# A change to a kernel

A Trainium2 kernel in raw Bass. Each change is traced through the code before it is run; then its result is given, and at the end why.

## The inputs

From the reference program:

~~~python
D_MODEL = 1024
BATCH = 1
SEQ = 1024
DEPTH = 1
DEC_BATCH = 8
DEC_SEQ = 8
PAST_LEN = 256
PAGE_SIZE = 128
POOL_WIDTH = D_MODEL // 4
SGU_WIDTH = D_MODEL // 4
ATT_WIDTH = D_MODEL // 2
MIX_WIDTH = POOL_WIDTH + SGU_WIDTH + ATT_WIDTH
POOL_WINDOWS = (2, 4, 8, 16)
POOL_GROUPS = len(POOL_WINDOWS)
POOL_GROUP_DIM = POOL_WIDTH // POOL_GROUPS
POOL_WMAX = max(POOL_WINDOWS)
POOL_BUF = POOL_WMAX - 1
SGU_GROUPS = 4
SGU_GROUP_DIM = SGU_WIDTH // SGU_GROUPS
SGU_CHUNK = 128
N_HEADS = 8
HEAD_DIM = ATT_WIDTH // N_HEADS
N_KV = 2
REP = N_HEADS // N_KV
N_BRANCH = 3
CMP_BLOCK = 32
CMP_HIDDEN = 2 * HEAD_DIM
SEL_BLOCK = 64
CMP_PER_SEL = SEL_BLOCK // CMP_BLOCK
N_SEL = 16
WINDOW = 512
Q_BLOCK = 128
FORCED_SCORE = 1e4
IN_WIDTH = POOL_WIDTH + 2 * SGU_WIDTH + ATT_WIDTH + N_BRANCH * 2 * N_KV * HEAD_DIM + N_HEADS * N_BRANCH
N_BUCKETS = 32
REL_MAX_DIST = 128
N_EXPERTS = 16
N_GROUPS = 4
EXPERTS_PER_GROUP = N_EXPERTS // N_GROUPS
TOP_K = 2
D_EXPERT = 512
LN_EPS = 1e-5
~~~

The reference program's inputs, by name, type and shape:

~~~text
x_prompt: float32 [1, 1024, 1024]
x_sample: float32 [8, 8, 1024]
cache_cmp_kv: float32 [1, 20, 128, 2, 2, 64]
cache_sel_kv: float32 [1, 20, 128, 2, 2, 64]
state_win_kv: float32 [1, 8, 256, 2, 2, 64]
state_pool: float32 [1, 8, 15, 256]
page_table: int32 [8, 2]
c_prompt: float32 [1, 1024]
c_sample: float32 [8, 1024]
w_in: float32 [1, 1024, 2072]
w_out: float32 [1, 1024, 1024]
pool_w: float32 [1, 4, 64, 64]
pool_scale: float32 [1, 256]
sgu_ln_g: float32 [1, 256]
sgu_ln_b: float32 [1, 256]
sgu_w: float32 [1, 4, 128, 128]
sgu_b: float32 [1, 4, 128]
cmp_pe: float32 [1, 2, 32, 64]
cmp_w1: float32 [1, 2, 2048, 128]
cmp_w2: float32 [1, 2, 128, 64]
rel_bias: float32 [32, 8]
w_mod: float32 [1, 1024, 6144]
b_mod: float32 [1, 6144]
ln_g: float32 [1, 2, 1024]
ln_b: float32 [1, 2, 1024]
router_w: float32 [1024, 16]
router_b: float32 [16]
moe_w_gate: float32 [1, 16, 1024, 512]
moe_w_up: float32 [1, 16, 1024, 512]
moe_w_down: float32 [1, 16, 512, 1024]
~~~

## The kernel

This version passes the check below. Parts that the changes do not touch are left out, as marked.

~~~python
import math
from contextlib import ExitStack
import numpy as np
import concourse.bass as bass
from concourse import mybir
F32, F32R, BF16, I32 = mybir.dt.float32, mybir.dt.float32r, mybir.dt.bfloat16, mybir.dt.int32
ALU, ACT, AX = mybir.AluOpType, mybir.ActivationFunctionType, mybir.AxisListType
P = 128
D = 1024
KT = D // P
SEQ, NB, JS = 1024, 8, 8
NS = NB * JS
NP_TILES = SEQ // P
NT = NP_TILES + 1
# ... lines 15 to 32 left out
NE, DE, MB = 16, 512, 128
# ... lines 34 to 59 left out
X1_ = L_ + 3 * PART
def keep_busy(c, pe, bank, count):
    for _ in range(count):
        pe.transpose(c.bank(bank)[:, 0:P], c.ident, c.ident)
def tile_rows(i):
    return P if i < NP_TILES else NS
def bucket(dist):
    n = np.maximum(dist, 0)
    half = NBUCK // 2
    nf = np.maximum(n, 1).astype(np.float32)
    large = half + (np.log(nf / np.float32(half)) / np.float32(math.log(128 / half)) * np.float32(NBUCK - half)).astype(np.int32)
    return np.where(n < half, n, np.minimum(large, NBUCK - 1))
def constants():
    c = {}
    r = np.arange(P)
    ident = np.eye(P)
    c["ident"] = ident
    dist = 1023 - np.arange(TABW)
    oh = np.zeros((NBUCK + 1, TABW))
    ok = dist >= 0
    oh[bucket(dist)[ok], np.arange(TABW)[ok]] = 1
    oh[NBUCK, ~ok] = 1
    c["onehot"] = oh
    tril = (r[:, None] <= r[None, :]).astype(float)
    s = np.arange(P) % NS
    blk = np.zeros((P, NS))
    blk[:NS] = (s[:NS, None] // JS == s[None, :NS] // JS)
    rep = np.zeros((P, NS))
    rep[:JS] = np.arange(JS)[:, None] == np.arange(NS)[None, :] % JS
    c["cph1"] = np.concatenate((tril, blk, rep), 1)
    share = np.zeros((P, 2, 16))
    for g, w in enumerate(WINDOWS):
        share[HD * (g % 2):HD * (g % 2) + HD, g // 2, :] = 1 / np.minimum(w, np.arange(16) + 1)
    c["share"] = share.reshape(P, 32)
    b4, rr, jj = r // 32, r % 32 // JS, r % JS
    selg = np.zeros((P, 2, P))
    for half in range(2):
        selg[(4 * half + b4) * JS + jj, half, r] = 1
    rowm = np.zeros((P, 2, NH, 3))
    for g in range(2):
        rowm[r, g, 4 * g + rr, :] = 1
    mine = np.zeros((P, 2, NB, JS))
    for half in range(2):
        mine[r, half, 4 * half + b4, :] = 1
    c["cph2"] = np.concatenate([a.reshape(P, -1) for a in (selg, rowm, mine, (1 - mine) * NEG)], 1)
    c["cph3"] = np.where(r[None, :] <= r[:, None], NEG, 0.0)
    strict = (r[:, None] < r[None, :]).astype(float)
    cols = [np.tile(NE - np.arange(NE), (P, 1)), np.tile(4 - np.arange(4), (P, 1)),
            np.tile(np.append(-1, MB * np.arange(1, 9)), (P, 1)), strict,
            np.tile(MB * (np.arange(NE)[:, None] > np.arange(NE)[None, :]).reshape(1, -1), (P, 1)),
            np.tile(r, (P, 1)), np.tile(P * np.arange(NT), (P, 1)), r[:, None]]
    c["cph4"] = np.concatenate(cols, 1)
    return {k: np.ascontiguousarray(v, np.float32) for k, v in c.items()}
CONST_SHAPES = {"ident": (P, P), "onehot": (NBUCK + 1, TABW), "cph1": (P, P + 2 * NS), "share": (P, 32),
                "cph2": (P, 2 * P + 48 + 4 * NS), "cph3": (P, P),
                "cph4": (P, NE + 4 + 9 + P + NE * NE + P + NT + 1)}
class Chip:
    pass
def allocate(c, drop, *tensors):
    for _ in range(drop):
        c.stacks.pop().close()
    c.stacks.append(ExitStack())
    return [c.stacks[-1].enter_context(c.nc.sbuf_tensor(name, [P, n], kind)) for name, n, kind in tensors]
def memory_mixer(c):
    c.h_hi, c.h_lo, c.b_parts, gap, c.l_parts = allocate(
        c, 0, ("h_hi", HALF_H, F32R), ("h_lo", HALF_H, F32R), ("b_parts", 2 * KT * 408, F32R),
        ("gap", KT * TOK - 2 * KT * 408, F32), ("l_parts", NH * D, F32R))
    c.low, = allocate(c, 1, ("low", L_, F32))
    c.high, = allocate(c, 0, ("high", ZR_ - L_, F32))
    c.top, = allocate(c, 0, ("top", END_ - ZR_, F32))
def memory_attention(c):
    c.score_parts, = allocate(c, 1, ("score_parts", 4 * SEQ + 2 * D, F32R))
def memory_output(c):
    c.wo_parts, c.mix_parts, c.high = allocate(
        c, 2, ("wo_parts", 2 * KT * D, F32R), ("mix_parts", 4 * D, F32R), ("high_2", 5 * D + P, F32))
def memory_routing(c):
    c.raw, c.work = allocate(c, 2, ("raw", 3 * PART, F32), ("work", 2 * D + 2 * DE, F32))
    c.w_hi, c.w_lo01 = allocate(c, 0, ("w_hi", 4 * PART, F32R), ("w_lo01", 2 * PART, F32R))
    c.scratch, c.scratch_16 = allocate(c, 0, ("scratch", 7168, F32), ("scratch_16", 4608, BF16))
def memory_experts(c):
# ... lines 140 to 146 stand in the diff
    c.keep = ctx.enter_context(nc.sbuf_tensor("keep", [P, KEEP], F32))
    c.psum = ctx.enter_context(nc.psum_tensor("psum", [P, 8 * 512], F32))
    c.sem = lambda name: ctx.enter_context(nc.semaphore(name))
    c.early = []
    def early_sem(name):
        c.early.append(nc.alloc_semaphore(name))
        return c.early[-1]
    c.early_sem = early_sem
    def view(off, *dims):
        n = 1
        for d in dims:
            n *= d
        at, home = (0, c.low) if off < L_ else (L_, c.high) if off < ZR_ else (ZR_, c.top)
        a = home[:, off - at:off - at + n]
        names = "abcd"[:len(dims)]
        if len(dims) == 1:
            return a
        lhs = " ".join(names)
        return a.rearrange(f"p ({lhs}) -> p {lhs}", **{k: d for k, d in zip(names, dims)})
    c.view = view
    c.bank = lambda b, n=512: c.psum[:, b * 512:b * 512 + n]
    keep = c.keep
    c.ident = keep[:, 0:P]
    c.gates = keep[:, P:P + 216].rearrange("p (a b) -> p a b", a=NT)
    c.xw = keep[:, P + 216:P + 234].rearrange("p (a b) -> p a b", a=NT)
    c.misc = keep[:, P + 234:KEEP]
    c.page = ctx.enter_context(nc.sbuf_tensor("page", [1, NB * NPAGE], I32))
    c.dest_i = ctx.enter_context(nc.sbuf_tensor("dest_i", [P, NT, 2], I32))
    c.dest_y = ctx.enter_context(nc.sbuf_tensor("dest_y", [P, NT, 2], I32))
    c.ids_i = ctx.enter_context(nc.sbuf_tensor("ids_i", [P, MAX_SLOTS + 1], I32))
    c.id_now = ctx.enter_context(nc.sbuf_tensor("id_now", [P, 1], I32))
    c.slot_e = ctx.enter_context(nc.sbuf_tensor("slot_e", [1, MAX_SLOTS], I32))
    c.start_e = ctx.enter_context(nc.sbuf_tensor("start_e", [1, NE + 1], I32))
    c.stacks = []
    memory_mixer(c)
    c.mod_d = nc.dram_tensor("mod_d", (9, 6 * D), F32).ap()
    c.tab_d = nc.dram_tensor("tab_d", (NH, TROWS, TABW), F32).ap()
    c.h2_d = nc.dram_tensor("h2_d", (TOK, D), F32).ap()
    c.y_d = nc.dram_tensor("y_d", ((MAX_SLOTS + 2) * MB, D), F32).ap()
    c.x1_d = nc.dram_tensor("x1_d", (TOK, D), F32).ap()
    c.mix = view(MIX_, KT, TOK)
    c.bias, c.bias_c = view(BIAS_, NH, NEAR), view(L_, NH, NC_P)
    c.qT = view(QT_, 4, TOK)
    c.k_raw, c.k_sample, c.k_first = view(KT_, 2, SEQ), view(KT_ + 2 * SEQ, 2, NS), view(K0_, 2, P)
    c.vs = view(VS_, NT, 2, 2, HD)
    c.modw = [view(W_ + 4 * D * n, 4, D) for n in range(4)] + [view(ZR_, 4, D)]
    c.modb = view(ZR_ + 4 * D, 6, MQ)
    c.cT = view(ZR_ + 4 * D + 6 * MQ, KT, 32)
    c.ln1_g = view(ZR_ + 4 * D + 7 * MQ, MQ)
    c.ln1_b = c.modb[:, 0, :]
    c.page_nat = [view(ZR_ + 512 * b, 2, 4, HD) for b in range(NB)]
    c.page_nat_in = [early_sem(f"page_nat_in{b}") for b in range(NB)]
    c.pe_n, c.pe_in = c.misc[:, 144:272], early_sem("pe_in")
    o = W_ + 2 * KT * 2 * 2 * (NC_P + NC_S * NB)
    c.cmp_w1 = view(o, 2, CB // 2, P)
    c.cmp_w2 = view(o + 4096, 2, HD)
    c.cmp_rows = [view(KVR_ + 512 * n, 2, 4, HD) for n in range(4)]
    c.cw_in = early_sem("cw_in")
    c.cmp_rows_in = [early_sem(f"cmp_rows_in{n}") for n in range(4)]
    c.modT = c.misc[:, 0:144].rearrange("p (a b) -> p a b", a=2 * KT)
    c.modw_in = [c.sem(f"modw_in{s}") for s in range(5)]
    c.modb_in, c.mod_half_done = c.sem("modb_in"), c.sem("mod_half_done")
    c.mods_ready, c.mods_out = c.sem("mods_ready"), c.sem("mods_out")
    c.fold_step, c.ln1_in = early_sem("fold_step"), early_sem("ln1_in")
    c.w_in_in = [early_sem(f"w_in_in{n}") for n in range(6)]
    c.out_done, c.cph_in = c.sem("out_done"), c.sem("cph_in")
    c.out_total = 0
    c.raw_in, c.lo_done, c.reloads = [[c.sem(f"raw_in{p}_{h}") for h in range(2)] for p in range(3)], [c.sem(f"lo_done{p}") for p in range(3)], c.sem("reloads")
    o = 0
    c.pool_w = view(S1_, 2, HD); o += 2 * HD
    c.pool_sc = view(S1_ + o, 2); o += 2
    c.sgu_wT = view(S1_ + o, 4, P); o += 4 * P
    c.sgu_wS = view(S1_ + o, 4, NS); o += 4 * NS
    c.sgu_b = view(S1_ + o, 2, P); o += 2 * P
    c.lnv_g = view(S1_ + o, PW)
    c.lnv_b = view(S1_ + o + PW, PW)
    c.p_last, c.p_new = c.lnv_g, c.lnv_b; o += 2 * PW
    c.pbuf = view(S1_ + o, PW); o += PW
    c.st = view(S1_ + o, 24); o += 24
    c.vn = [view(S1_ + o + PW * s, PW) for s in range(2)]
# ... lines 227 to 252 left out
def mod_vector(c, dve, v):
# ... lines 254 to 259 left out
    if v == 4:
# ... lines 261 to 263 left out
        shift, scale, offset = c.modb[:, 3, :], c.ln1_g, c.ln1_b
# ... lines 265 to 267 left out
        ins = dve.tensor_tensor(m, m, scale, ALU.mult)
    ins.then_inc(c.mods_ready, 1)
def mod_bias_load(c, pool, first, count):
    for q in range(4):
        src = bass.AP(tensor=c.t["b_mod"].tensor, offset=first * D + MQ * q, ap=[[0, 9], [D, count], [1, MQ]])
        pool.dma_start(c.modb[32 * q:32 * q + 9, first:first + count, :], src).then_inc(c.modb_in, 16)
# ... lines 274 to 301 left out
def weight_unit(c, u):
    for st, units in enumerate((A_UNITS, B_UNITS, C_UNITS)):
        n = u - FIRST_UNIT[st]
        if n < units:
            ks = slice(n * KT // units, (n + 1) * KT // units)
            return c.w_raw[st][:, ks, :], [a[:, ks, :] for a in c.w_parts[st]]
# ... lines 308 to 312 left out
def block_projection(c):
    nc, t, sem = c.nc, c.t, c.early_sem
    smp = NP_TILES
# ... lines 316 to 329 left out
    stats, mv, rstd = c.st[:, 0:6], c.st[:, 8:10], c.st[:, 12:13]
# ... lines 331 to 336 left out
    (xT_ready, hx_act, hx_dve, h_hi, h_lo, w_hi, w_lo, z_ready, z_act, z_dve, kT_ready, kT_evac, st_ready, sqrt_done,
     vn_ready, sg_ready, sg_evac, link) = (sem(n) for n in (
# ... lines 339 to 353 left out
    with nc.Block() as block:
        @block.sync
        def _(sp):
            w_src = t["w_in"][0].rearrange("(k p) n -> p k n", p=P)
            def load_x(i):
# ... lines 359 to 361 left out
                src = t["x_prompt"][0, i * P:(i + 1) * P, :] if i < smp else t["x_sample"].rearrange("b j d -> (b j) d")
# ... lines 363 to 432 left out
        def _(pool):
            def store_a(i):
                T, s = tile_rows(i), i % 2
                pool.wait_ge(z_act, i + 1)
                for name, br, at in (("cmp", 0, 0), ("sel", 1, 2 * P)):
                    if i < smp:
# ... lines 439 to 443 left out
            def store_b(i):
# ... lines 445 to 447 left out
                if i < smp:
# ... lines 449 to 452 left out
                if 4 <= i < smp:
# ... lines 454 to 457 left out
                if i == smp:
# ... lines 459 to 477 left out
            pool.dma_start(t["o_sgu_s"][0].rearrange("b j w -> (b j) w"), c.vn[smp % 2][0:NS, :]).then_inc(sgv_out, 16)
# ... lines 479 to 493 left out
        def _(pe):
# ... lines 495 to 540 left out
            def natural(n):
                st, i = n // NT, n % NT
# ... lines 543 to 545 left out
                hi, lo = c.w_parts[st]
                units = (A_UNITS, B_UNITS, C_UNITS)[st]
                for k in range(KT):
                    if n == 0 and k == 4:
                        transposes(1)
                    if st == 0 and k % 4 == 0:
                        pe.wait_ge(h_lo, 2 * i + 1 + k // 4)
                    if i == 0 and k * units % KT == 0:
                        pe.wait_ge(w_lo, FIRST_UNIT[st] + k * units // KT + 1)
                    for left, right in ((0, hi), (0, lo), (1, hi)):
                        mm = pe.matmul(stage_bank(n)[0:T, 0:WIDTHS[st]], h_parts[left][:, k, at:at + T], right[:, k, :],
                                       start=(k == 0 and left == 0 and right is hi), stop=(k == KT - 1 and left == 1))
                mm.then_inc(z_ready, 1)
            def keys(n):
                st, i = n // NT, n % NT
# ... lines 561 to 564 left out
                src = kv_b[i % 2] if st else kv_a[i % 2][:, 2 * P:]
                pe.transpose(c.bank(6)[:, 0:T], src[0:T, :], c.ident[0:T, 0:T]).then_inc(kT_ready, 1)
            def gating(i):
# ... lines 568 to 573 left out
                w = c.sgu_wT if i < smp else c.sgu_wS
# ... lines 575 to 639 left out
            for n in range(3 * NT):
                st, i = n // NT, n % NT
                natural(n)
                if st == 0 and i + 2 < NT:
# ... lines 644 to 646 left out
                if st == 2 and i >= 1:
# ... lines 648 to 650 left out
            for n in range(N_GROUPS_T):
                group(n)
                if n == 0:
                    gating(smp)
# ... lines 655 to 666 left out
        def _(act):
# ... lines 668 to 684 left out
            def h_part(i):
# ... lines 686 to 690 left out
                if i < smp:
                    for k in range(4):
                        a = act.activation(h[:, k, :], c.bank(2 * (i % 2))[:, k * P:(k + 1) * P], ACT.Identity,
                                           bias=c.modT[:, k, 0:1], scale=c.modT[:, KT + k, 0:1])
# ... lines 695 to 717 left out
            for n in range(2 * NT):
                st, i = n // NT, n % NT
# ... lines 720 to 722 left out
                if st == 0:
# ... lines 724 to 753 left out
            for n in range(N_GROUPS_T):
                if n >= 2:
                    for j, w in enumerate(CUTS):
# ... lines 757 to 761 left out
                        else:
                            act.activation(c.qT[:, n - 4, toks], piece_bank(pc)[:, 0:w], ACT.Identity, scale=SCALE)\
# ... lines 764 to 776 left out
        def _(dve):
            links = [0]
            def linked(ins):
                links[0] += 1
                ins.then_inc(link, 1)
                dve.wait_ge(link, links[0])
# ... lines 783 to 786 left out
            def h_values(i):
# ... lines 788 to 791 left out
                if i < smp:
# ... lines 793 to 797 left out
                for half in range(2):
# ... lines 799 to 801 left out
                    scale, shift = (c.modT[:, KT * v + 4 * half:KT * v + 4 * half + 4, 1:9].unsqueeze(3).to_broadcast([P, 4, NB, JS])
                                    for v in (1, 0))
                    linked(dve.tensor_tensor(dst, src, scale, ALU.mult))
# ... lines 805 to 812 left out
            def keys_out(n):
                st, i = n // NT, n % NT
                T = tile_rows(i)
                dve.wait_ge(kT_ready, n + 1)
                dst = c.k_first[:, st, :] if i == 0 else c.k_raw[:, st, i * P:i * P + T] if i < smp else c.k_sample[:, st, :]
                dve.tensor_copy(dst, c.bank(6)[:, 0:T]).then_inc(kT_evac, 1)
            def gated(i):
# ... lines 820 to 822 left out
                if i < smp:
# ... lines 824 to 828 left out
            def normed(i):
                n = 2 * NT + i
                T = tile_rows(i)
                z, vn = stage_bank(n)[0:T, 0:PW], c.vn[i % 2][0:T, :]
                dve.wait_ge(z_ready, n + 1)
                linked(dve.bn_stats(stats[0:T, :], z))
                linked(dve.bn_aggr(mv[0:T, :], stats[0:T, :]))
                dve.tensor_scalar(mv[0:T, 1:2], mv[0:T, 1:2], EPS, None, ALU.add).then_inc(st_ready, 1)
                dve.wait_ge(sqrt_done, i + 1)
                linked(dve.reciprocal(rstd[0:T, :], rstd[0:T, :]))
                if i >= 2:
                    dve.wait_ge(sg_ready, i - 1)
                dve.tensor_scalar(vn, z, mv[0:T, 0:1], rstd[0:T, :], ALU.subtract, ALU.mult).then_inc(z_dve, 1)
                dve.wait_ge(z_dve, i + 1)
                if i == 0:
                    dve.wait_ge(small_in, 16 * 11)
                linked(dve.tensor_tensor(vn, vn, c.lnv_g[0:T, :], ALU.mult))
                dve.tensor_tensor(vn, vn, c.lnv_b[0:T, :], ALU.add).then_inc(vn_ready, 1)
# ... lines 847 to 916 left out
            for n in range(2 * NT):
                st, i = n // NT, n % NT
                if st == 0 and i + 2 < NT:
# ... lines 920 to 924 left out
                if st == 0 and 3 <= i < 3 + B_UNITS:
                    part_low(FIRST_UNIT[1] + i - 3)
                if st == 1 and i in (3, 4):
                    part_low(FIRST_UNIT[2] + i - 3)
                if st == 1 and i == 5:
                    mod_vector(c, dve, 2)
            for i in range(NT):
                normed(i)
# ... lines 933 to 942 left out
            for n in range(N_GROUPS_T):
                if n == 0:
                    mod_vector(c, dve, 5)
                    gated(smp)
# ... lines 947 to 1072 left out
def block_prompt_attention(c):
    nc, t, sem = c.nc, c.t, c.sem
# ... lines 1075 to 1112 left out
    (s_ps, s_ev, e_ev, t_ps, r_dve, r_act, v_ps, o_ev, cs_ev, ce_ev, cn_ev, cf_ev, wide, window_set, link, zero_set) = (
        sem(n) for n in ("ps_ps", "ps_ev", "pexp_ev", "pt_ps", "pr_dve", "pr_act", "pv_ps", "po_ev", "cs_ev", "ce_ev",
                         "cn_ev", "cf_ev", "cf_wide", "window_set", "p_link", "pc_zero"))
# ... lines 1116 to 1156 left out
    def key_groups(n):
        return [(br, 2 * (n - first) + m) for br, first in first_key_step.items() if first <= n < first + 2 for m in range(2)]
    out_step = place["sample", 5] + 6
    for n in range(N + 4):
# ... lines 1161 to 1172 left out
        if is_last_pair(n - 3):
            turn_number(("scale", prompt_at(n - 3) // 4), True)
# ... lines 1175 to 1194 left out
    with nc.Block() as block:
        @block.sync
        def _(sp):
# ... lines 1198 to 1209 left out
            first = (NE + 2) * MB
            sp.dma_start(c.y_d[first:].rearrange("(n p) d -> p n d", p=P),
                         c.view(BIAS_, D).unsqueeze(1).to_broadcast([P, MAX_SLOTS - NE, D])).then_inc(unused_out, 16)
            sp.dma_start(t["o_y_p"][0], row_broadcast(t["ln_b"], D, D, SEQ)).then_inc(filled, 16)
# ... lines 1214 to 1222 left out
        def _(pe):
# ... lines 1224 to 1336 left out
            def sample_out():
# ... lines 1338 to 1366 left out
            def scale_turn(b):
                what = ("scale", b)
# ... lines 1369 to 1374 left out
            for n in range(N + 4):
# ... lines 1376 to 1400 left out
                if n == out_step:
                    sample_out()
# ... lines 1403 to 1407 left out
        def _(pool):
# ... lines 1409 to 1417 left out
            for b in range(2 * NP_TILES):
                pool.wait_ge(cf_ev, b + 1)
                if b >= 2:
                    pool.wait_ge(t_ps, number["scale", b - 2] + 1)
                pool.tensor_copy(cf_wide[b % 2], cf[b % 2].unsqueeze(2).to_broadcast([P, NH, HD])).then_inc(wide, 1)
        @block.scalar
        def _(act):
            def exponentials(n):
# ... lines 1426 to 1434 left out
                for g in range(2):
                    act.wait_ge(s_ev, 2 * (first_piece[n + 1] - 1) + g + 1)
                    x = pb[n % 3][:, g, 0:w]
                    act.activation(x, x, ACT.Exp, bias=mx[:, at + g:at + g + 1], scale=-1.0, accum_out=sums[g]).then_inc(e_ev, 1)
            def key_high(part):
                br, half = part // 2, part % 2
# ... lines 1441 to 1476 left out
            for n in range(N + 5):
# ... lines 1478 to 1483 left out
                if is_last_pair(n - 4):
                    b = prompt_at(n - 4) // 4
                    what = ("scale", b)
# ... lines 1487 to 1506 left out
        def _(dve):
            links = [0]
            def linked(ins):
                links[0] += 1
                ins.then_inc(link, 1)
                dve.wait_ge(link, links[0])
# ... lines 1513 to 1557 left out
            def branch_result(b):
                i, br = TILE_ORDER[b // 2], b % 2
                dve.wait_ge(r_act, act_upto[number["scale", b] + 1])
# ... lines 1561 to 1633 left out
            def sample_out():
# ... lines 1635 to 1644 left out
            def key_low(part):
                br, half = part // 2, part % 2
                dve.wait_ge(k_hi_set, part + 1)
# ... lines 1648 to 1663 left out
            for n in range(N + 5):
# ... lines 1665 to 1693 left out
                if n == out_step:
                    sample_out()
# ... lines 1696 to 1707 left out
def block_output(c):
    nc, t, sem = c.nc, c.t, c.sem
    o = W_ + KT * D
    g1, scale2, shift2, lng, lnb, t0, t2_even, squares = (c.view(o + D * n, D) for n in range(8))
    t2 = [t2_even, c.view(W_, D)]
    scale2s, shift2s = (c.view(L_ + D * n, D) for n in (0, 1))
    st = c.view(o + 8 * D, 24)
    g1s = squares
# ... lines 1716 to 1725 left out
    total, less, less32, var, rstd, eps = (st[:, 4 * n:4 * n + 1] for n in range(6))
# ... lines 1727 to 1729 left out
    (o_ps, o_ev, mean_ready, var_ready, x1_ready, h2_ready, t_ps, t_ev, r_ps, r_ev, link) = (
        sem(n) for n in ("oo_ps", "oo_ev", "o_mean", "o_var", "x1_ready", "h2_ready", "ot_ps", "ot_ev", "r_ps", "r_ev", "o_link"))
    wo_hi, wo_lo, mix_hi, mix_lo, squared, eps_set = (sem(n) for n in ("wo_hi", "wo_lo", "mix_hi", "mix_lo", "o_squared", "o_eps"))
    p_ev, s_ps, pick_set = sem("o_parts"), sem("o_sums"), sem("o_pick")
    smp = NP_TILES
    tiles = (smp,) + tuple(range(smp))
    with nc.Block() as block:
        @block.sync
        def _(sp):
# ... lines 1739 to 1741 left out
            def load_x(s):
                i = tiles[s]
                T = tile_rows(i)
                src = t["x_prompt"][0, i * P:(i + 1) * P, :] if i < smp else t["x_sample"].rearrange("b j d -> (b j) d")
# ... lines 1746 to 1768 left out
        def _(pe):
            def project(s, first):
                i = tiles[s]
                if first == 0:
# ... lines 1773 to 1776 left out
                    if i < smp:
                        pe.wait_ge(mix_lo, i + 1)
                for k in range(first, first + 4):
                    if i == 0:
                        pe.wait_ge(wo_lo, k + 1)
                    for n in range(2):
                        if i == smp:
# ... lines 1784 to 1790 left out
                if first:
# ... lines 1792 to 1830 left out
        def _(act):
# ... lines 1832 to 1849 left out
            def variance(s):
                T = tile_rows(tiles[s])
                act.wait_ge(mean_ready, s + 1)
                act.activation(squares[0:T, :], t0[0:T, :], ACT.Square, bias=less32[0:T, :], scale=1.0 / 32,
                               accum_out=var[0:T, :]).then_inc(squared, 1)
                act.wait_ge(squared, s + 1)
                act.activation(var[0:T, :], var[0:T, :], ACT.Sqrt, bias=eps[0:T, :]).then_inc(var_ready, 1)
            high_parts(0)
            act.wait_ge(eps_set, 1)
# ... lines 1859 to 1862 left out
            for s in range(NT + 2):
# ... lines 1864 to 1869 left out
                if 2 <= s + 1 < smp:
                    high_parts(s + 1)
            act.activation(squares[0:1, 0:1], eps[0:1, :], ACT.Sigmoid)
        @block.vector
        def _(dve):
            links = [0]
            def linked(ins):
                links[0] += 1
                ins.then_inc(link, 1)
                dve.wait_ge(link, links[0])
            dve.memset(c.logits, 0.0)
            dve.memset(eps, EPS).then_inc(eps_set, 1)
# ... lines 1882 to 1885 left out
            def residual(s):
                i = tiles[s]
                T = tile_rows(i)
                if i == smp:
                    dve.wait_ge(vec2_in, 48)
                if s == 1:
                    dve.wait_ge(g1_in, 16)
                dve.wait_ge(o_ps, s + 1)
                b = (s % 2) * 1024
                if i < smp:
                    dve.tensor_tensor(t0[0:T, :], c.psum[0:T, b:b + D], g1[0:T, :], ALU.mult).then_inc(o_ev, 1)
                else:
                    dve.tensor_tensor(t0[0:T, 0:512], c.psum[0:T, b:b + 512], g1s[0:T, 0:512], ALU.mult)
                    dve.tensor_tensor(t0[0:T, 512:], c.psum[NS:P, b:b + 512], g1s[0:T, 512:], ALU.mult).then_inc(o_ev, 1)
                dve.wait_ge(o_ev, s + 1)
                dve.wait_ge(c.x1_in[s], 16)
                linked(dve.scalar_tensor_tensor(out=t0[0:T, :], in0=x1[s % 2][0:T, :], scalar=ALPHA, in1=t0[0:T, :],
                                                op0=ALU.mult, op1=ALU.add, accum_out=total[0:T, :]))
                dve.tensor_scalar(less32[0:T, :], total[0:T, :], -1.0 / (32 * D), None, ALU.mult).then_inc(mean_ready, 1)
                linked(dve.tensor_scalar(less[0:T, :], total[0:T, :], -1.0 / D, None, ALU.mult))
            def normed(s):
                i = tiles[s]
                T = tile_rows(i)
                if s == 1:
                    dve.wait_ge(vec_in, 32)
                dve.wait_ge(var_ready, s + 1)
                linked(dve.reciprocal(rstd[0:T, :], var[0:T, :]))
                if s >= 2:
                    dve.wait_ge(h2_out, 16 * (s - 1))
                    dve.wait_ge(t_ps, s - 1)
                out = t2[s % 2][0:T, :]
                linked(dve.scalar_tensor_tensor(out=out, in0=t0[0:T, :], scalar=less[0:T, :],
                                                in1=(scale2 if i < smp else scale2s)[0:T, :], op0=ALU.add, op1=ALU.mult))
                dve.scalar_tensor_tensor(out=out, in0=out, scalar=rstd[0:T, :], in1=(shift2 if i < smp else shift2s)[0:T, :],
                                         op0=ALU.mult, op1=ALU.add).then_inc(h2_ready, 1)
                if s == 0:
                    dve.wait_ge(ln_in, 32)
                out = x1[s % 2][0:T, :]
                linked(dve.scalar_tensor_tensor(out=out, in0=t0[0:T, :], scalar=less[0:T, :], in1=lng[0:T, :],
                                                op0=ALU.add, op1=ALU.mult))
                dve.scalar_tensor_tensor(out=out, in0=out, scalar=rstd[0:T, :], in1=lnb[0:T, :],
                                         op0=ALU.mult, op1=ALU.add).then_inc(x1_ready, 1)
# ... lines 1928 to 1941 left out
            for s in range(NT + 2):
                if s < NT:
                    residual(s)
                if s >= 2:
                    logits(s - 2)
                if s < NT:
                    normed(s)
                if 2 <= s + 1 < smp:
                    low_parts(s + 1)
            dve.wait_ge(r_ev, NT)
def block_routing(c):
    nc, t, sem = c.nc, c.t, c.sem
# ... lines 1954 to 1963 left out
    strict, before, place_n, tile_at, row = new(P), new(NE, NE), new(P), new(NT), new(1)
# ... lines 1965 to 1991 left out
    sg, cnt_ready, cnt_ps, before_ps, dest_ready, ids_ps, tab_ready, link, picked, chosen, place_set, first_ps, first_id, consts_in = (
        sem(n) for n in ("sig_ready", "cnt_ready", "cnt_ps", "before_ps", "dest_ready", "ids_ps", "tab_ready", "r_link",
                         "picked", "chosen", "place_set", "first_ps", "first_id", "consts_in"))
# ... lines 1995 to 1997 left out
    with nc.Block() as block:
# ... lines 1999 to 2013 left out
        def _(pool):
# ... lines 2015 to 2017 left out
            for n, width in enumerate((8, 4, 2, 1)):
                pool.wait_ge(picked, n + 1)
                out = mine[:, :, 0:width] if width > 1 else c.xw.rearrange("p i k -> p k i").unsqueeze(3)
# ... lines 2021 to 2028 left out
        def _(dve):
            links = [0]
            def linked(ins):
                links[0] += 1
                ins.then_inc(link, 1)
                dve.wait_ge(link, links[0])
# ... lines 2035 to 2169 left out
def block_experts(c):
    nc, t, sem = c.nc, c.t, c.sem
# ... lines 2172 to 2176 left out
        sem(n) for n in ("x8_ps", "x8_hi", "x8_lo", "gate8_done", "up8_done", "silu8", "a_ready",
                         "a_hi", "a_lo", "y_act", "y_second", "y_out"))
# ... lines 2179 to 2187 left out
    def expert_loop(eng, first, slot, split):
# ... lines 2189 to 2203 left out
        first()
# ... lines 2205 to 2209 left out
    with nc.Block() as block:
# ... lines 2211 to 2285 left out
        def _(act):
# ... lines 2287 to 2296 left out
                    ins = act.copy(xT[0][:, 512 * h:512 * h + 512], c.bank(4 + h))
                ins.then_inc(x_hi, 1)
            def aT_part(s):
                act.wait_ge(a_ps, s + 1)
                act.wait_ge(a_hi, s + 1)
                act.copy(aT[0], c.bank(6)).then_inc(a_hi, 1)
            def y_part(s):
                act.wait_ge(down_done, s + 1)
                act.wait_ge(y_out, s * 16 + 16)
                act.copy(y[:, 0:512], c.bank(2)).then_inc(y_act, 1)
                act.copy(y[:, 512:], c.bank(3)).then_inc(y_second, 1)
                act.wait_ge(y_act, s + 1)
                act.wait_ge(y_second, s + 1)
                act.dma_start(c.y_d[bass.ds(s * MB, MB), :], y).then_inc(y_out, 16)
            def slot(s, among):
                act.wait_ge(gate_done, s + 1)
                act.wait_ge(a_ready, s + 1)
                act.activation(sg, c.bank(0), ACT.Silu).then_inc(sil, 1)
                aT_part(s)
                among(0)
                act.wait_ge(up_done, s + 1)
                x_part(s + 1)
                among(1)
                y_part(s)
                among(2)
            act.sem_inc(y_out, 16)
            act.sem_inc(a_hi, 1)
            def first():
                x_part(0)
                for h in range(2):
                    act.wait_ge(c.raw_in[2][h], 16)
                    at = PART * 2 + h * PART // 2
                    act.copy(c.w_hi[:, at:at + PART // 2], c.raw[:, at:at + PART // 2]).then_inc(hi_done[2], 1)
            expert_loop(act, first, slot, split)
            n = slots(act)
            aT_part(n)
            y_part(n)
            act.wait_ge(y_out, n * 16 + 32)
            act.sem_inc(fetches, 1)
        @block.vector
        def _(dve):
            def split(p, e, odd, begun, halves=range(2)):
                for h in halves:
                    dve.wait_ge(hi_done[p], e * 2 + 1 + h)
                    o, at = PART * p + h * PART // 2, place(p, odd) + h * PART // 2
                    low = c.w_lo01[:, at:at + PART // 2] if p < 2 else c.w_lo2[:, at - 2 * PART:at - 2 * PART + PART // 2]
                    dve.tensor_tensor(low, c.raw[:, o:o + PART // 2],
                                      c.w_hi[:, at:at + PART // 2].bitcast(F32), ALU.subtract).then_inc(c.lo_done[p], 1)
            def x_part(s):
                dve.wait_ge(x_hi, s + 1)
                for h in range(2):
                    cols = slice(512 * h, 512 * h + 512)
                    ins = dve.tensor_tensor(xT[1][:, cols], c.bank(4 + h), xT[0][:, cols].bitcast(F32), ALU.subtract)
                ins.then_inc(x_lo, 1)
            def aT_part(s):
                dve.wait_ge(a_hi, s + 2)
                dve.wait_ge(a_lo, s + 1)
                dve.tensor_tensor(aT[1], c.bank(6), aT[0].bitcast(F32), ALU.subtract).then_inc(a_lo, 1)
            def first():
                split(0, 0, 0, None, (1,))
                x_part(0)
                split(1, 0, 0, None)
                split(2, 0, 0, None)
            def slot(s, among):
                aT_part(s)
                among(0)
                dve.wait_ge(sil, s + 1)
                dve.wait_ge(up_done, s + 1)
                dve.tensor_tensor(a, c.bank(1), sg, ALU.mult).then_inc(a_ready, 1)
                x_part(s + 1)
                among(1)
                among(2)
            dve.sem_inc(a_ready, 1)
            dve.sem_inc(a_lo, 1)
            expert_loop(dve, first, slot, split)
            aT_part(slots(dve))
def block_combine(c):
    nc, t, sem = c.nc, c.t, c.sem
    RY = NT
    def part(n, count=1):
# ... lines 2377 to 2397 stand in the diff
        @block.tensor
        def _(pe):
            for i in range(ON_DVE, NT):
                T = tile_rows(i)
                pe.wait_ge(d_done, i + 1 - ON_DVE)
                pe.wait_ge(y_in[i % RY], 32 * (i // RY + 1))
                if i >= 4 + ON_DVE:
                    pe.wait_ge(g2_done, i - 3)
                for n in range(2):
                    for k in range(2):
                        mm = pe.matmul(c.bank(2 * (i % 4) + n)[0:T, :], diag[0:T, i, k, 0:T],
                                       yy[i % RY][k][0:T, 512 * n:512 * n + 512], start=(k == 0), stop=(k == 1))
                mm.then_inc(y_sum, 1)
        @block.gpsimd
        def _(pool):
            def fetch(i):
                T = tile_rows(i)
                for k in range(2):
                    pool.indirect_dma_start(yy[i % RY][k][0:T, :], None, c.y_d,
                                            bass.IndirectOffsetOnAxis(ap=c.dest_y[0:T, i, k:k + 1], axis=0)).then_inc(y_in[i % RY], 16)
            for i in range(RY):
# ... lines 2419 to 2425 stand in the diff
            for i in range(ON_DVE, NT):
                T = tile_rows(i)
# ... lines 2428 to 2437 stand in the diff
                act.wait_ge(sum_ready, i + 1)
                act.activation(q[:, 8:9], q[:, 0:1], ACT.Identity, scale=-1.0 / (32 * D)).then_inc(less_done, 1)
                act.activation(q[:, 4:5], q[:, 0:1], ACT.Identity, scale=-1.0 / D).then_inc(less_done, 1)
                act.wait_ge(less_done, 2 * i + 1)
                act.activation(squares[0:T, :], acc[i % 2][0:T, :], ACT.Square, bias=q[:, 8:9], scale=1.0 / 32,
                               accum_out=q[:, 12:13]).then_inc(squared, 1)
                act.wait_ge(squared, i + 1)
                act.activation(q[:, 12:13], q[:, 12:13], ACT.Sqrt, bias=eps[0:T, :]).then_inc(var_ready, 1)
                if i >= 1:
                    scale(i - 1)
        @block.vector
        def _(dve):
            links = [0]
            def linked(ins):
                links[0] += 1
                ins.then_inc(link, 1)
                dve.wait_ge(link, links[0])
            def residual(i):
                T = tile_rows(i)
# ... lines 2457 to 2464 stand in the diff
                    dve.wait_ge(y_sum, i + 1 - ON_DVE)
                    total = c.psum[0:T, D * (i % 4):D * (i % 4) + D]
                dve.tensor_tensor(ac, total, (g2 if i < smp else g2s)[0:T, :], ALU.mult).then_inc(g2_done, 1)
                dve.wait_ge(g2_done, i + 1)
                dve.wait_ge(c.x1_in[i], 32)
                q = st[0:T, 24 * (i % 2):24 * (i % 2) + 24]
                dve.scalar_tensor_tensor(out=ac, in0=x1[0:T, i, :], scalar=ALPHA, in1=ac, op0=ALU.mult, op1=ALU.add,
                                         accum_out=q[:, 0:1]).then_inc(sum_ready, 1)
# ... lines 2473 to 2481 stand in the diff
                dve.wait_ge(var_ready, i + 1)
                if i < smp:
                    if i >= 2:
                        dve.wait_ge(scaled, i - 1)
                    dve.reciprocal(q[:, 16:17], q[:, 12:13]).then_inc(n_ready, 1)
                    return
                linked(dve.reciprocal(q[:, 16:17], q[:, 12:13]))
                dve.scalar_tensor_tensor(out=out, in0=out, scalar=q[:, 16:17], in1=lnb2[0:T, :],
                                         op0=ALU.mult, op1=ALU.add).then_inc(b_done, 1)
            dve.memset(eps, EPS).then_inc(eps_set, 1)
            linked(dve.tensor_tensor(both, c.xw[:, :, 0], c.xw[:, :, 1], ALU.add))
            linked(dve.reciprocal(both, both))
            dve.tensor_tensor(c.xw, c.xw, both.unsqueeze(2).to_broadcast([P, NT, 2]), ALU.mult).then_inc(shares, 1)
            dve.wait_ge(shares, 1)
            dve.wait_ge(c.v_in, 64)
            for i in range(NT):
                residual(i)
                if i >= 1:
                    normed(i - 1)
            normed(smp)
        @block.sync
# ... lines 2503 to 2512 stand in the diff
CONST_INPUTS = ("ident", "onehot", "cph1", "share", "cph2", "cph3", "cph4")
INPUTS = ("x_prompt", "x_sample", "cache_cmp_kv", "cache_sel_kv", "state_win_kv", "state_pool", "page_table",
          "c_prompt", "c_sample", "w_in", "w_out", "pool_w", "pool_scale", "sgu_ln_g", "sgu_ln_b", "sgu_w", "sgu_b",
          "cmp_pe", "cmp_w1", "cmp_w2", "rel_bias", "w_mod", "b_mod", "ln_g", "ln_b", "router_w", "router_b",
          "moe_w_gate", "moe_w_up", "moe_w_down")
OUTPUTS = (("o_y_p", (1, SEQ, D)), ("o_y_s", (NB, JS, D)),
           ("o_cmp_p", (1, 1, SEQ, 2, NKV, HD)), ("o_cmp_s", (1, NB, JS, 2, NKV, HD)),
           ("o_sel_p", (1, 1, SEQ, 2, NKV, HD)), ("o_sel_s", (1, NB, JS, 2, NKV, HD)),
           ("o_win_p", (1, 1, 512, 2, NKV, HD)), ("o_win_s", (1, NB, PAST, 2, NKV, HD)),
           ("o_pool_p", (1, 1, PBUF, PW)), ("o_pool_s", (1, NB, PBUF, PW)), ("o_sgu_s", (1, NB, JS, PW)))
def build_program(nc, t):
    with ExitStack() as ctx:
        c = setup(nc, ctx, t)
        for part in BLOCKS:
            part(c)
        while c.stacks:
            c.stacks.pop().close()
def kernel(**inputs):
    import concourse.bacc as bacc
    from concourse.bass_utils import run_bass_kernel_spmd
    nc = bacc.Bacc("TRN2", target_bir_lowering=False, num_devices=1)
    arrays, t = {}, {}
    made = constants()
    for name in INPUTS + CONST_INPUTS:
        a = np.ascontiguousarray(made[name] if name in made else inputs[name])
        arrays[f"in_{name}"] = a
        t[name] = nc.dram_tensor(f"in_{name}", a.shape, mybir.dt.from_np(a.dtype), kind="ExternalInput").ap()
    for name, shape in OUTPUTS:
        t[name] = nc.dram_tensor(f"out_{name}", shape, F32, kind="ExternalOutput").ap()
    build_program(nc, t)
    r = run_bass_kernel_spmd(nc, [arrays], core_ids=[0])
    return tuple(r.results[0][f"out_{name}"] for name, _ in OUTPUTS)
~~~

## The check

Each version is built for the chip and then run in the instruction-level simulator with its race detector on. The run must end, and the outputs must be finite and agree with the reference within bounds. A version can fail by a data race, a semaphore race, a deadlock, NaN or inf, wrong values, a read of memory that it has not written, or a refusal by the build. The simulator fills memory that was never written with NaN and refuses most reads of bytes that still belong to an earlier tile. The race detector takes semaphore waits and drains, with what follows from them, as order. Queue order serves between TensorE's matmuls and transposes, except in the row-tile case below; on another engine it does not order a compute instruction's write after an earlier compute instruction's read, whatever the distance. It also counts as data races, when nothing orders them, two engines on one PSUM bank and 32-partition quadrant, reads included; two matmuls from different row tiles of one tiling mode into one bank and quadrant; and two Pool instructions in which different Q7 cores both read or both write the same 16 partitions, the cores being counted from each operand's start partition. A wait on an engine's compute instruction covers its earlier compute instructions. Most reads of SBUF or PSUM bytes last written under another tensor's name are refused, padding included.

## Change 1, to the kernel above

~~~diff
--- before.py
+++ after.py
@@ -140,7 +140,7 @@
     c.w_lo2, c.x_parts, c.a_parts = allocate(
         c, 1, ("w_lo2", 2 * PART, F32R), ("x_parts", 2 * D, F32R), ("a_parts", 2 * DE, F32R))
 def memory_combine(c):
-    c.combine, = allocate(c, 2, ("combine", 2 * NT * D + 7 * D + 64 + NT * 2 * P, F32))
+    c.combine, = allocate(c, 2, ("combine", 2 * NT * D + 10 * D + 64 + NT * 2 * P, F32))
 def setup(nc, ctx, t):
     c = Chip()
     c.nc, c.t = nc, t
@@ -2377,21 +2377,23 @@
         return c.combine[:, D * n:D * (n + count)]
     yy = [[part(2 * s + k) for k in range(2)] for s in range(RY)]
     acc = [part(2 * RY + s) for s in range(2)]
-    nrm = [part(2 * RY + 2 + s) for s in range(3)]
-    g2s = part(2 * RY + 5)
+    NN = 6
+    nrm = [part(2 * RY + 2 + s) for s in range(NN)]
+    g2s = part(2 * RY + 2 + NN)
     x1 = c.raw[:, 0:NT * D].rearrange("p (i d) -> p i d", i=NT)
     lng2, lnb2, g2 = (c.raw[:, D * (NT + n):D * (NT + n + 1)] for n in range(3))
-    o = (2 * RY + 6) * D
-    squares = part(2 * RY + 6)
+    o = (2 * RY + 3 + NN) * D
+    squares = part(2 * RY + 3 + NN)
     o += D
     st, eps, both = c.combine[:, o:o + 48], c.combine[:, o + 48:o + 49], c.combine[:, o + 49:o + 49 + NT]
     shares = sem("y9_shares")
     diag = c.combine[:, o + 64:o + 64 + NT * 2 * P].rearrange("p (i k q) -> p i k q", i=NT, k=2)
-    n_ready, scaled, sample_out = sem("n9_ready"), sem("n9_scaled"), sem("y9_sample")
+    n_ready, scaled, sample_out, once_out = sem("n9_ready"), sem("n9_scaled"), sem("y9_sample"), sem("y9_once")
     y_in = [sem(f"y9_in{s}") for s in range(RY)]
-    done = [sem(f"y9_out{s}") for s in range(3)]
-    b_done, d_done, y_sum, g2_done, sum_ready, less_done, squared, var_ready, eps_set, link = (
-        sem(n) for n in ("b9_done", "d9_done", "y9_sum", "g29_done", "m9_ready", "less9_done", "s9_squared", "v9_ready", "e9_set", "l9"))
+    reused = NT - NN
+    done = [sem(f"y9_out{s}") for s in range(reused)]
+    b_done, d_done, y_sum, g2_done, sum_ready, less_done, squared, var_ready, eps_set, link, half_sum = (
+        sem(n) for n in ("b9_done", "d9_done", "y9_sum", "g29_done", "m9_ready", "less9_done", "s9_squared", "v9_ready", "e9_set", "l9", "h9_sum"))
     smp = NP_TILES
     ON_DVE = 2
     with nc.Block() as block:
@@ -2419,7 +2421,8 @@
                 fetch(i)
             for i in range(smp):
                 pool.wait_ge(scaled, i + 1)
-                pool.dma_start(t["o_y_p"][0, i * P:(i + 1) * P, :], nrm[i % 3], accum_op=ALU.add).then_inc(done[i % 3], 16)
+                pool.dma_start(t["o_y_p"][0, i * P:(i + 1) * P, :], nrm[i % NN],
+                               accum_op=ALU.add).then_inc(done[i] if i < reused else once_out, 16)
         @block.scalar
         def _(act):
             act.wait_ge(shares, 1)
@@ -2428,10 +2431,12 @@
                 for k in range(2):
                     a = act.activation(diag[0:T, i, k, :], c.ident[0:T, :], ACT.Identity, scale=c.xw[0:T, i, k:k + 1])
                 a.then_inc(d_done, 1)
+            act.wait_ge(y_in[1], 32)
+            act.activation(yy[1][0], yy[1][0], ACT.Identity, scale=c.xw[:, 1, 0:1]).then_inc(half_sum, 1)
             act.wait_ge(eps_set, 1)
             def scale(i):
                 act.wait_ge(n_ready, i + 1)
-                act.activation(nrm[i % 3], nrm[i % 3], ACT.Identity, scale=st[:, 24 * (i % 2) + 16:24 * (i % 2) + 17]).then_inc(scaled, 1)
+                act.activation(nrm[i % NN], nrm[i % NN], ACT.Identity, scale=st[:, 24 * (i % 2) + 16:24 * (i % 2) + 17]).then_inc(scaled, 1)
             for i in range(NT):
                 T = tile_rows(i)
                 q = st[0:T, 24 * (i % 2):24 * (i % 2) + 24]
@@ -2457,8 +2462,12 @@
                 ac = acc[i % 2][0:T, :]
                 if i < ON_DVE:
                     dve.wait_ge(y_in[i], 32)
-                    linked(dve.tensor_scalar(ac, yy[i][0][0:T, :], c.xw[0:T, i, 0:1], None, ALU.mult))
-                    linked(dve.scalar_tensor_tensor(out=ac, in0=yy[i][1][0:T, :], scalar=c.xw[0:T, i, 1:2], in1=ac,
+                    first = yy[i][0][0:T, :]
+                    if i == 0:
+                        linked(dve.tensor_scalar(first, first, c.xw[0:T, i, 0:1], None, ALU.mult))
+                    else:
+                        dve.wait_ge(half_sum, 1)
+                    linked(dve.scalar_tensor_tensor(out=ac, in0=yy[i][1][0:T, :], scalar=c.xw[0:T, i, 1:2], in1=first,
                                                     op0=ALU.mult, op1=ALU.add))
                     total = ac
                 else:
@@ -2473,9 +2482,9 @@
             def normed(i):
                 T = tile_rows(i)
                 q = st[0:T, 24 * (i % 2):24 * (i % 2) + 24]
-                out = nrm[i % 3][0:T, :]
-                if i >= 3:
-                    dve.wait_ge(done[i % 3], 16 * (i // 3))
+                out = nrm[i % NN][0:T, :]
+                if i >= NN:
+                    dve.wait_ge(done[i - NN], 16)
                 dve.wait_ge(less_done, 2 * i + 2)
                 linked(dve.scalar_tensor_tensor(out=out, in0=acc[i % 2][0:T, :], scalar=q[:, 4:5], in1=lng2[0:T, :],
                                                 op0=ALU.add, op1=ALU.mult))
@@ -2503,10 +2512,11 @@
         def _(sp):
             sp.dma_start(g2s[0:NS, :], sample_rows(c, 5)).then_inc(c.v_in, 16)
             sp.wait_ge(b_done, 1)
-            sp.dma_start(t["o_y_s"].rearrange("b j d -> (b j) d"), nrm[smp % 3][0:NS, :]).then_inc(sample_out, 16)
+            sp.dma_start(t["o_y_s"].rearrange("b j d -> (b j) d"), nrm[smp % NN][0:NS, :]).then_inc(sample_out, 16)
             sp.wait_ge(c.out_done, c.out_total)
-            for s in range(3):
-                sp.wait_ge(done[s], 16 * ((smp - s + 2) // 3))
+            for s in range(reused):
+                sp.wait_ge(done[s], 16)
+            sp.wait_ge(once_out, 16 * (smp - reused))
             sp.wait_ge(sample_out, 16)
 BLOCKS = (block_projection, retire_early_semaphores, memory_attention, block_prompt_attention, memory_output, block_output, memory_routing, block_routing,
           memory_experts, block_experts, memory_combine, block_combine)
~~~

### Trace

1. The hunks in order.
   - `memory_combine`: the `combine` tensor grows from 7·D to 10·D, plus the unchanged parts.
   - `block_combine` setup: `NN = 6` buffers in `nrm` instead of 3. `g2s`, `squares`, `st`, `eps`, `both` and `diag` move up. New semaphores are `once_out` and `half_sum`; `done` has `reused = NT - NN` entries.
   - Pool: store of tile i reads `nrm[i % NN]` and increments `done[i]` or `once_out`.
   - ACT: one new in-place activation on `yy[1][0]`, with a `y_in[1]` wait and a `half_sum` increment; `scale` uses `i % NN`.
   - DVE `residual`: tile 0 is scaled in place in `yy[0][0]`, tile 1 waits on `half_sum`, and the sum goes to `ac`.
   - DVE `normed`: buffer and wait for reuse change.
   - SP: sample store from `nrm[smp % NN]`, with new final waits.

2. Layout, with NT = 9, RY = 9, D = 1024. `yy` takes parts 0 to 17, `acc` 18 and 19, `nrm` 20 to 25. `g2s` is part(18+2+6) = 26 and `squares` is part(18+3+6) = 27. `o = 27·D`, then `o += D` gives 28·D. `st` is 48 words, `eps` is word 48, `both` words 49 to 57, and `diag` starts at word 64 and has 9·2·128 = 2304 words. The end is 28·1024 + 64 + 2304 = 31040. The allocation is 18432 + 10240 + 64 + 2304 = 31040. Nothing overlaps and nothing runs past the end.

3. Does the larger tensor fit? The stack in `memory_combine` drops two entries, leaving `raw` and `work`. `raw` must hold 12·D words = 3·PART, so PART = 4096 and `raw` is 49152 bytes; `work` is 12288. With `combine` at 124160 the sum is 185600 bytes. The expert phase holds the same two plus 65536 for `w_hi`, 32768 for `w_lo01`, 32768 for `w_lo2`, 8192 for `x_parts` and 4096 for `a_parts`: 204800 bytes. The permanent tensors are common to both, so combine stays 19200 bytes below a phase that already builds. It fits.

4. Are there stale bytes under the new name? `nrm[0..5]` is first written by the first `scalar_tensor_tensor` of `normed`, whose inputs are `acc` and `lng2`, not `nrm`. Tiles 0 to 7 write all 128 partitions, and tile 8 writes and stores only 64 of `nrm[2]`. `g2s` rows 0:NS come from the SP load, and `c.v_in` is waited at 64 before the loop. `squares` is only a write target. The moved `st` columns are each written before their use: 0 by `accum_out`, 8 and 4 by ACT, 12 by `accum_out`, 16 by `reciprocal`. This closes.

5. Reuse of `nrm`. `reused` = 3. Tiles 0, 1, 2 use `nrm[0..2]`, and their stores increment `done[0..2]`. Tiles 3, 4, 5 use fresh buffers 3, 4, 5, so no wait is needed.
   - Tile 6 writes `nrm[0]` after `done[0]` ≥ 16, which is store 0.
   - Tile 7 writes `nrm[1]` after `done[1]`.
   - Tile 8 writes `nrm[2]` after `done[2]`, and SP stores `nrm[8 % 6]` = `nrm[2]` after `b_done`.
   Each `done` has exactly one DMA, so 16 means that it has landed, as the Trainium skill's DMA page states for the full increment. Store 0 was issued after `scaled` ≥ 1, so ACT's in-place write is covered too.

6. Could `once_out` be a semaphore race, with five DMAs in flight on one semaphore? Tiles 3 to 7 add 5·16 = 80. The only wait is `16 * (smp - reused)` = 80, by SP at the end. The DMA page's warning concerns an intermediate value filled by a later transfer; 80 is the complete total, so no subset can satisfy it. `done[0..2]` are each waited at 16, their only increment. Every store is awaited.

7. Did the removed `done` waits for tiles 3 to 5 order anything else? The candidate is `q[:, 16:17]`, read by `scale(i)` on ACT and rewritten two tiles later. For i = 3, `dve.wait_ge(scaled, 2)` covers `scale(1)`, which used the same parity; for i = 7, `scaled` ≥ 6 covers `scale(5)`. Tile 8 has no `scaled` wait and rewrites slot 0 column 16, which `scale(6)` reads. ACT issues `scale(6)` at the end of trip 7, before the trip 8 `Sqrt` that brings `var_ready` to 9, and DVE waits for 9. The check lets that wait cover ACT's earlier instructions. Ordered.

8. `acc` slots: `residual(2)` writes through `ac` into `acc[0]`. The Square of tile 0 on ACT reads it, and `normed(0)` waited `var_ready` ≥ 1 before its end. DVE's own read was `linked`. Later trips keep the same pattern: `normed(6)` precedes `residual(8)`.

9. New ACT instruction. It reads and writes `yy[1][0]` on 128 partitions, all of which belong to full tile 1. `y_in[1]` ≥ 32 is both fetches of slot 1, since RY = 9 gives each slot one pair. The scale `c.xw[:, 1, 0:1]` was normalised by DVE, and ACT's first line waits `shares`. Identity with a [P,1] scale on fp32 in SBUF is legal and is used in the diag loop. Does PE also read `yy[1]`? Its loop starts at ON_DVE = 2, so no.

10. DVE side for tile 1: it waits `y_in[1]`, then `half_sum` ≥ 1, then reads `first` as `in1` and `yy[1][1]` as `in0`, and writes `acc[1]`. `half_sum` rides on the producing activation. For tile 0 the in-place `tensor_scalar` is `linked`, so the following read has its wait. Values: xw0·y0, then xw1·y1 + that, for each tile; the scaling is applied once. Both inputs start at partition 0, the same quadrant.

11. Can the new wait on ACT close a cycle? ACT needs `y_in[1]`, from Pool, whose fetch loop precedes all its `scaled` waits. `half_sum` comes before ACT's `eps_set` wait and the tile loop, so DVE in `residual(1)` waits on nothing that needs `normed(0)`. `d_done` increments all precede the new wait, so PE is not held. DVE tile 0 finishes `residual(0)` without ACT. After `half_sum`, ACT takes `sum_ready` ≥ 1, already given. No cycle.

12. Semaphore count: the change adds two names (`once_out`, `half_sum`) while `done` stays at 3. The Trainium skill gives 256 per core. The full list lies partly in left-out lines, so the total cannot be formed; the printed names suggest room.

13. Weighing: the riskiest new access is ACT's in-place scaling of `yy[1][0]`, closed by `act.wait_ge(y_in[1], 32)` before and `dve.wait_ge(half_sum, 1)` after. Buffer reuse closes on `dve.wait_ge(done[i - NN], 16)`. No fault was found on any schedule; a small doubt stays on the semaphore total. The forecast is a pass.

Verdict before the run: it passes the check (chance of passing: 92 in 100).

### Result

The version passed the check. It also gave the right result on a Trainium2 chip.

## Why change 1 passed

A near version failed with a semaphore race:

~~~text
SemaphoreRace: Activation (I-11116) increments semaphore 231:y9_once from 80 to 96 and is not ordered after Pool (I-11259)'s wait for it >= 80, which can be met by Pool (I-11007) (incremented it to 16), Pool (I-11009) (incremented it to 32), Pool (I-11011) (incremented it to 48), Pool (I-11013) (incremented it to 64), Pool (I-11015) (incremented it to 80) and also by Pool (I-11009) (incremented it to 32), Pool (I-11011) (incremented it to 48), Pool (I-11013) (incremented it to 64), Pool (I-11015) (incremented it to 80) and this update: on hardware the wait may pass after either.
~~~

From that version to this one (the hunks that bear on the fault; 2 others are left out):

~~~diff
--- before.py
+++ after.py
@@ -2389,5 +2389,5 @@
     shares = sem("y9_shares")
     diag = c.combine[:, o + 64:o + 64 + NT * 2 * P].rearrange("p (i k q) -> p i k q", i=NT, k=2)
-    n_ready, scaled, once_out = sem("n9_ready"), sem("n9_scaled"), sem("y9_once")
+    n_ready, scaled, sample_out, once_out = sem("n9_ready"), sem("n9_scaled"), sem("y9_sample"), sem("y9_once")
     y_in = [sem(f"y9_in{s}") for s in range(RY)]
     reused = NT - NN
@@ -2451,8 +2449,6 @@
                 act.wait_ge(squared, i + 1)
                 act.activation(q[:, 12:13], q[:, 12:13], ACT.Sqrt, bias=eps[0:T, :]).then_inc(var_ready, 1)
-                if 1 <= i < smp:
+                if i >= 1:
                     scale(i - 1)
-            act.wait_ge(b_done, 1)
-            act.dma_start(t["o_y_s"].rearrange("b j d -> (b j) d")[:, 0:512], nrm[smp % NN][0:NS, 0:512]).then_inc(once_out, 16)
         @block.vector
         def _(dve):
@@ -2510,20 +2504,19 @@
             dve.wait_ge(shares, 1)
             dve.wait_ge(c.v_in, 64)
-            for i in range(smp):
+            for i in range(NT):
                 residual(i)
                 if i >= 1:
                     normed(i - 1)
-            normed(smp - 1)
-            residual(smp)
             normed(smp)
         @block.sync
         def _(sp):
             sp.dma_start(g2s[0:NS, :], sample_rows(c, 5)).then_inc(c.v_in, 16)
-            sp.wait_ge(b_done, 2)
-            sp.dma_start(t["o_y_s"].rearrange("b j d -> (b j) d")[:, 512:], nrm[smp % NN][0:NS, 512:]).then_inc(once_out, 16)
+            sp.wait_ge(b_done, 1)
+            sp.dma_start(t["o_y_s"].rearrange("b j d -> (b j) d"), nrm[smp % NN][0:NS, :]).then_inc(sample_out, 16)
             sp.wait_ge(c.out_done, c.out_total)
             for s in range(reused):
                 sp.wait_ge(done[s], 16)
-            sp.wait_ge(once_out, 16 * (smp - reused + 2))
+            sp.wait_ge(once_out, 16 * (smp - reused))
+            sp.wait_ge(sample_out, 16)
 BLOCKS = (block_projection, retire_early_semaphores, memory_attention, block_prompt_attention, memory_output, block_output, memory_routing, block_routing,
           memory_experts, block_experts, memory_combine, block_combine)
~~~

The weak place is the shared semaphore `once_out`. Pool's stores of tiles 3 to 7 add 5·16 = 80, and SP waits for `16 * (smp - reused)` = 80. That is the whole total, and Pool's queue is the only one that adds to it. The sample store counts elsewhere: `nrm[smp % NN][0:NS, :]).then_inc(sample_out, 16)`, with its own `sp.wait_ge(sample_out, 16)`.

The near version let ACT and SP store the two halves of the sample output on `once_out`, giving 7·16 = 112. SP's printed wait for 112 was complete. The message names a different wait, by Pool (I-11259) for 80, which stands in no printed line. ACT's half, incrementing from 80 to 96, was not ordered after that wait. The wait could be met by all five Pool stores, or by ACT's increment with a Pool store still missing. The rule comes from the message: different sets of increments must not be able to meet one wait. The DMA page gives the same arithmetic for two DMAs in flight on one semaphore. Removing ACT's `dma_start` and moving SP's to `sample_out` leaves one set that reaches 80. Harm on a chip from the near version: not run.

The reuse of `nrm` holds by `dve.wait_ge(done[i - NN], 16)`, one store per semaphore.

The trace in hindsight. The forecast was right. Step 6 decided it, by the full total of 80, but it did not name the separate `sample_out` as the protection. Its "The only wait is" 80 "by SP" holds for printed lines only; the near message shows a Pool wait for 80 too, likely here as well.

Step 11, "already given", is false: nothing orders `sum_ready` before ACT arrives; `residual(0)` simply needs nothing from ACT.

Step 12 guessed that "the printed names suggest room". The near message numbers `y9_once` 231. If ids run in order, 9 + 3 + 11 later names end at 254 there and at 255 here, the last of 256 counted from 0. The pass settles that doubt. Step 3's sums, 185600 and 204800 bytes, recount correctly.

To carry over. When several DMA stores share one completion semaphore, check that each wait asks for the full total, or that every increment it does not count is ordered after the wait or after the increments it counts; give a store from another engine its own semaphore, as a wait for one engine's share may exist that the source does not print.
